# A change to a kernel

A Trainium2 kernel in raw Bass. Each change is traced through the code before it is run; then its result is given, and at the end why.

## The inputs

From the reference program:

~~~python
D_MODEL = 2048
BATCH = 1
SEQ = 128
DEPTH = 4
DEC_BATCH = 1
DEC_SEQ = 256
PAST_LEN = 128
GRID_W = 64
N_MIXERS = 3
N_A = (DEPTH + 2) // 3
N_B = (DEPTH + 1) // 3
N_C = DEPTH // 3
NORM_EPS = 1e-6
MLA_HEADS = 16
QK_NOPE = 128
QK_ROPE = 64
V_HEAD = 128
KV_LORA = 512
MLA_WIDTH = MLA_HEADS * V_HEAD
MLA_NQ = MLA_HEADS * (QK_NOPE + QK_ROPE)
MLA_IN = MLA_NQ + KV_LORA + QK_ROPE + MLA_WIDTH
ROPE_BASE = 10000.0
Q_BLOCK = 128
S5_WIDTH = D_MODEL
S5_GROUP = 16
S5_GROUPS = S5_WIDTH // S5_GROUP
S5_STATE = 64
DT_MIN = 1e-3
DT_MAX = 1e-1
GLA_HEADS = 4
GLA_DK = D_MODEL // 2 // GLA_HEADS
GLA_DV = D_MODEL // GLA_HEADS
GATE_RANK = 16
GATE_NORM = 16.0
GLA_CHUNK = 64
GLA_NK = GLA_HEADS * GLA_DK
GLA_NV = GLA_HEADS * GLA_DV
GLA_IN = 2 * GLA_NK + 2 * GLA_NV + 2 * GATE_RANK
kernel_name = "hybrid_diffusion_mla_s5_gla_step"
~~~

The reference program's inputs, by name, type and shape:

~~~text
x_prompt: float32 [1, 128, 2048]
x_sample: float32 [1, 256, 2048]
cache_mla_ckv: float32 [1, 2, 128, 512]
cache_mla_krope: float32 [1, 2, 128, 64]
state_s5: float32 [1, 1, 2, 128, 64, 2]
state_gla: float32 [1, 1, 2, 4, 256, 512]
c: float32 [1, 2048]
c_ctx: float32 [2048]
ada_w: float32 [4, 2048, 6144]
ada_b: float32 [4, 6144]
norm_pre: float32 [4, 2048]
norm_post: float32 [4, 2048]
mla_w_in: float32 [2, 2048, 5696]
mla_kv_norm: float32 [2, 512]
mla_w_ukv: float32 [2, 512, 4096]
mla_w_out: float32 [2, 2048, 2048]
s5_w_in: float32 [1, 2048, 4096]
s5_a_re: float32 [1, 2, 128, 64]
s5_a_im: float32 [1, 2, 128, 64]
s5_log_dt: float32 [1, 2, 128]
s5_b_re: float32 [1, 2, 128, 64, 16]
s5_b_im: float32 [1, 2, 128, 64, 16]
s5_c_re: float32 [1, 2, 128, 16, 64]
s5_c_im: float32 [1, 2, 128, 16, 64]
s5_d: float32 [1, 2048]
s5_w_glu: float32 [1, 2048, 2048]
s5_b_glu: float32 [1, 2048]
s5_w_out: float32 [1, 2048, 2048]
gla_w_in: float32 [1, 2048, 6176]
gla_w_g2: float32 [1, 2, 16, 1024]
gla_b_g: float32 [1, 2, 1024]
gla_norm: float32 [1, 512]
gla_w_out: float32 [1, 2048, 2048]
~~~

## The kernel

This version passes the check below. Parts that the changes do not touch are left out, as marked.

~~~python
from contextlib import ExitStack
import numpy as np
import concourse.bass as bass
from concourse import mybir
ALU = mybir.AluOpType
ACT = mybir.ActivationFunctionType
AX = mybir.AxisListType
F32 = mybir.dt.float32
U32 = mybir.dt.uint32
F32R = mybir.dt.float32r
P = 128
D = 2048
KT = D // P
CTX, LAT, PAST = 128, 256, 128
TOK = CTX + LAT
# ... lines 16 to 20 left out
GC = 512
HEADS, NOPE, ROPE, VH, LORA = 16, 128, 64, 128, 512
NQ = HEADS * (NOPE + ROPE)
KEYS = CTX + LAT + PAST
SM_SCALE = float(NOPE + ROPE) ** -0.5
ROPE_BASE, GRID_W = 10000.0, 64
SG, SC, SN, ST = 128, 16, 64, 8
SCH = TOK // ST
# ... lines 29 to 35 stand in the diff
    c = {}
    c["ident"] = np.eye(P, dtype=np.float32)
    half = ROPE // 2
    inv = 1.0 / (np.float32(ROPE_BASE) ** (np.arange(0, half, 2, dtype=np.float32) / half))
# ... lines 40 to 43 left out
    for r in range(P):
        d = r % ROPE
        a = ang[d // half].astype(np.float32)[:, d % (half // 2)]
        cos[r], sin[r] = np.cos(a), np.sin(a)
        first = d % half < half // 2
        partner = r + half // 2 if first else r - half // 2
# ... lines 50 to 58 left out
def layer_jobs(layers):
    jobs = []
    for l in layers:
        jobs += {
            0: [(f"q{l}", 8, 384), (f"ckv{l}", 1, GC), (f"krope{l}", 1, ROPE), (f"gate{l}", 4, GC), (f"ukv{l}", 2, GC),
                (f"out{l}", 4, GC)],
            1: [(f"{name}{l}", 4, GC) for name in ("u", "gate", "glu", "out")],
            2: [(f"q{l}", 2, GC), (f"k{l}", 2, GC), (f"v{l}", 4, GC), (f"r{l}", 4, GC), (f"glr{l}", 1, 2 * GRANK),
                (f"out{l}", 4, GC)],
        }[l % 3]
    return jobs
def banks_used(name):
    if name[:3] in ("ckv", "out") or name[0] == "v" or (name[0] == "q" and int(name[1:]) % 3 == 0):
        return NT
    if name[:3] == "glr" or name[:5] == "krope":
        return 1
    if name[:3] == "ukv":
        return 0
    return 4
def ada_after(layers):
    at = {}
    for l in layers:
        if l + 1 < DEPTH:
            hosts = {0: [("q", 8), ("gate", 4)], 1: [("u", 4), ("gate", 4), ("glu", 4)],
                     2: [("q", 2), ("k", 2), ("v", 4), ("r", 4)]}[l % 3]
            for n, (job, g) in enumerate((f"{name}{l}", g) for name, groups in hosts for g in range(groups)):
                at[job, g] = ADA_LAYER * (l + 1) + n
# ... lines 86 to 95 stand in the diff
    return ring
def stage_list(layers):
# ... lines 98 to 102 left out
    names += ["ada.ready"]
    kinds = {0: ("projected", "kv_rstd", "kv_normed", "kv_transposed", "kv_copied", "rotated", "roped", "attended", "split"),
             1: ("projected", "gated_y", "glu", "split"), 2: ("projected", "z0", "z_taken0", "z1", "z_taken1", "abs", "softplus", "log_gates", "attended", "split")}
# ... lines 106 to 110 left out
def build(nc, ins, outs, consts, layers=range(DEPTH)):
    ctx = ExitStack()
    with ctx:
        def sb(name, shape, dt=F32):
# ... lines 115 to 122 stand in the diff
        vecs = sb("vecs", [P, 4, P])
        mod = sb("mod", [P, DEPTH, 48, 2])
        silu_pad = sb("silu_pad", [P, 2 * KT + 30])
        silu_c = silu_pad[:, 0:2 * KT].rearrange("p (k c) -> p k c", c=2)
        small = sb("small", [P, 64])
        arena = sb("arena", [P, ARENA])
        with nc.sbuf_tensor("hT_lo", [P, KT, TOK], F32R) as hT_lo, nc.sbuf_tensor("hT_hi", [P, KT, TOK], F32R) as hT_hi:
            pass
        scratch = sb("scratch", [P, 2 * KT * TOK])
        h32 = scratch[:, 0:KT * TOK].rearrange("p (a b) -> p a b", a=KT)
        ring = ring_order(layers)
        RING = {key: r for r, key in enumerate(ring)}
        ADA_AFTER = ada_after(layers)
# ... lines 136 to 141 stand in the diff
        def view(at, *shape):
            n = int(np.prod(shape))
            assert at + n <= ARENA, (at, shape)
# ... lines 145 to 151 left out
            if len(shape) == 4:
                return v.rearrange("p (a b c d) -> p a b c d", a=shape[0], b=shape[1], c=shape[2])
# ... lines 154 to 160 stand in the diff
        hi_ready = sem("hi_ready")
        lo_ready = sem("lo_ready")
        chunk_used = sem("chunk_used")
# ... lines 164 to 177 left out
        class Stages:
            def __init__(self, eng):
                self.eng, self.n = eng, 0
            def at(self, name):
                assert stage_names[self.n] == name, (stage_names[self.n], name)
                self.eng.drain().then_inc(stage_done, 1)
                self.n += 1
                self.eng.wait_ge(stage_done, 3 * self.n)
        def chunk(name, g, s):
            return DENSE[name, g, s]
        def taken_before(name, g, m):
# ... lines 189 to 251 stand in the diff
        ADA_BEFORE_MIX = 2 * ADA_LAYER + 7
        def pe_ada_part(pe, a, s):
            if s == 0 and a == ADA_BEFORE_MIX + 1:
                pass
            elif s == 0 and a % ADA_LAYER:
                pe_ada_turn(pe, a - 1)
# ... lines 258 to 270 stand in the diff
            for j in range(4):
                at = 8 * (a % ADA_LAYER) + 2 * j
                nc.tensor.matmul(banks[5][:, at:at + 2], ada_rows(a)[:, j * P:(j + 1) * P], ada_pick, start=True, stop=True)
            nc.tensor.drain().then_inc(ada_turned, 1)
        def ada_rows(a):
            n = a % ADA_LAYER
            if a < ADA_LAYER:
# ... lines 278 to 284 stand in the diff
            nc.scalar.drain().then_inc(ada_copied, 1)
        def dve_ada(l):
            nc.vector.wait_ge(ada_turned, ADA_LAYER * (l + 1) + l)
# ... lines 288 to 291 left out
        jobs = layer_jobs(layers)
        def split_chunk(eng, name, g, s):
# ... lines 294 to 325 stand in the diff
            groups = [j[1] for j in jobs if j[0] == name][0]
            for g in range(groups):
# ... lines 328 to 335 stand in the diff
            if eng == "act" and (name, groups - 1) in ADA_AFTER:
                act_ada(ADA_AFTER[name, groups - 1])
        def bank_ready(eng, name, g, m):
            eng.wait_ge(sums_ready, SUMS[name, g] + m + 1)
        def bank_free(eng, m):
            eng.drain().then_inc(bank_taken[m], 1)
        h_splits = {"act": 0, "dve": 0}
        def split_h(eng, quarters=range(4)):
            for q in quarters:
                k = slice(4 * q, 4 * q + 4)
                h_splits[eng] += 1
                if eng == "act":
                    nc.scalar.activation(hT_hi[:, k, :], h32[:, k, :], ACT.Copy)
                    nc.scalar.drain().then_inc(h_hi_ready, 1)
                else:
                    nc.vector.wait_ge(h_hi_ready, h_splits[eng])
                    nc.vector.tensor_tensor(hT_lo[:, k, :], h32[:, k, :], hT_hi[:, k, :], ALU.subtract)
        def act_copy(out, in_):
            return nc.scalar.activation(out, in_, ACT.Copy)
        VEC = {"c_ctx": (0, 0), "c": (0, 16), "b_glu": (0, 32), "d": (0, 48), "norm_pre": (0, 64),
               "norm_post": (1, 0), "gla_b_g": (1, 64), "ada0": (2, 0), "ada1": (3, 0)}
        rows_v = view(0, 4, P)
        def vec(name, at=0, n=16):
            tile_, col = VEC[name]
            return vecs[:, tile_, col + at:col + at + n]
# ... lines 361 to 366 left out
        ckv_hi = hT_hi[:, :, :].rearrange("p a b -> p (a b)")[:, 0:4 * KEYS].rearrange("p (a b) -> p a b", a=4)
        ckv_lo = hT_hi[:, :, :].rearrange("p a b -> p (a b)")[:, 4 * KEYS:8 * KEYS].rearrange("p (a b) -> p a b", a=4)
# ... lines 369 to 455 left out
        def pe_mla(pe, st, l):
# ... lines 457 to 462 left out
            if l + 1 < DEPTH:
                pe_ada_turn(pe, ADA_LAYER * (l + 2) - 1)
# ... lines 465 to 467 left out
            for kt in range(4):
                for t in range(4):
                    nc.tensor.transpose(banks[kt][:, t * P:(t + 1) * P], ckv_sb[:, t, kt * P:(kt + 1) * P], ident[:, :])
            nc.tensor.transpose(banks[4][:, TOK:KEYS], kr_sb[:, 3, :], ident[:, :])
# ... lines 472 to 474 left out
            for j in range(9):
                src = qr[:, j, CTX:TOK] if j < 8 else krT[:, CTX:TOK]
                nc.tensor.matmul(banks[j // 2][:, (j % 2) * LAT:(j % 2 + 1) * LAT], swap_t, src, start=True, stop=True)
# ... lines 478 to 480 left out
        def seen(t):
            return (0, CTX) if t == 0 else (CTX, KEYS)
# ... lines 483 to 487 left out
        probsT_copied = sem("probsT_copied")
        heads_ready = sem("heads_ready")
# ... lines 490 to 496 stand in the diff
            return banks[2 * (h % 2) + (t == 2)][:, 384:512] if t == 0 else banks[2 * (h % 2) + (t == 2)][:, 0:384]
        def copy_piece(eng, l, pair, j):
            unit, copy = {"act": (nc.scalar, act_copy), "dve": (nc.vector, nc.vector.tensor_copy)}[eng]
            if j % 2 != (eng == "dve"):
                return
            unit.wait_ge(kv_ready, 32 * nth(l) + 4 * pair + j + 1)
            if j < 2:
                copy(kT[:, pair % 2, j, :], banks[7][:, :])
            else:
                t = 2 * (j - 2)
                copy(v_sb[:, pair % 2, t:t + 2, :], banks[7][:, :].rearrange("p (a b) -> p a b", a=2))
            unit.drain().then_inc(kv_copied, 1)
        def pe_attention(pe, st, l):
            base = 16 * nth(l)
# ... lines 511 to 535 stand in the diff
                if h >= 2:
                    pe.wait_ge(exps_ready, base + h - 1)
# ... lines 538 to 548 left out
            for h in range(HEADS):
                n, pair, hh = base + h, h // 2, h % 2
                if h + 1 < HEADS:
                    scores(h + 1)
                if pair + 1 < 8:
                    piece(pair + 1, 2 * hh)
# ... lines 555 to 562 left out
                if pair + 1 < 8:
                    piece(pair + 1, 2 * hh + 1)
                pe.wait_ge(probsT_copied, 2 * (n + 1))
                pe.wait_ge(kv_copied, 2 * base + 4 * pair + 4)
# ... lines 567 to 640 left out
        def act_mla(act, st, l):
            def q_write(g):
                for m in range(2):
                    bank_ready(nc.scalar, f"q{l}", g, m)
                    act_copy(qn[:, 2 * g + m, :], banks[m][:, 0:TOK])
# ... lines 646 to 648 left out
            def ckv_write(g):
                for t in range(NT):
                    bank_ready(nc.scalar, f"ckv{l}", g, t)
                    act_copy(ckv_sb[:, t, :], banks[t][:, :])
# ... lines 653 to 655 left out
            def gate_write(g):
                for m in range(4):
                    bank_ready(nc.scalar, f"gate{l}", g, m)
# ... lines 659 to 664 stand in the diff
            nc.scalar.activation(rs, ss, ACT.Sqrt, scale=1.0 / LORA, bias=eps_c)
            st.at(f"mix{l}.projected")
# ... lines 667 to 669 left out
            for kt in range(4):
                act_copy(ckv_hi[:, kt, :], banks[kt][:, :])
# ... lines 672 to 769 left out
        def dve_mla(dve, st, l):
# ... lines 771 to 777 left out
            def krope_write(g):
                bank_ready(nc.vector, f"krope{l}", g, 0)
                nc.vector.tensor_copy(krT[:, 0:TOK], banks[0][:, 0:TOK])
# ... lines 781 to 786 stand in the diff
            nc.vector.reciprocal(rs, rs)
            st.at(f"mix{l}.kv_rstd")
# ... lines 789 to 794 left out
            nc.vector.tensor_copy(krT[:, TOK:KEYS], banks[4][:, TOK:KEYS])
            nc.vector.tensor_copy(kr_sb[:, 0, 0:ROPE], banks[4][:, 0:ROPE])
            for kt in range(4):
                dve.wait_ge(ckv_hi_ready, 4 * nth(l) + kt + 1)
                nc.vector.tensor_tensor(ckv_lo[:, kt, :], banks[kt][:, :], ckv_hi[:, kt, :], ALU.subtract)
            st.at(f"mix{l}.kv_copied")
            st.at(f"mix{l}.rotated")
            for j in range(9):
                dst = qr[:, j, CTX:TOK] if j < 8 else krT[:, CTX:TOK]
                nc.vector.tensor_tensor(rope_tmp[:, j % 2, :], banks[j // 2][:, (j % 2) * LAT:(j % 2 + 1) * LAT], sin_t, ALU.mult)
                nc.vector.tensor_tensor(dst, dst, cos_t, ALU.mult)
                nc.vector.drain()
                nc.vector.tensor_tensor(dst, dst, rope_tmp[:, j % 2, :], ALU.add)
            nc.vector.memset(kr_pad, 0.0)
            nc.vector.drain()
            for hh in range(2):
                rows = slice(hh * ROPE, (hh + 1) * ROPE)
                nc.vector.tensor_copy(kr_pad[rows, hh, :], krT[rows, :])
# ... lines 813 to 906 left out
        def pe_gla(pe, st, l):
# ... lines 908 to 927 left out
            for h in range(GH):
                vh = slice(h * GDV, (h + 1) * GDV)
                for d in range(2):
# ... lines 931 to 953 left out
                    for step, (chain, t, b, first, last) in enumerate(g_steps(d)):
                        rows = slice(b * GCH, (b + 1) * GCH)
                        toks = slice(t * P + b * GCH, t * P + (b + 1) * GCH)
                        if not last:
                            pair = (6, 0)[m % 2]
# ... lines 959 to 986 left out
        def act_gla(act, st, l):
# ... lines 988 to 1017 left out
            for h in range(GH):
                for d in range(2):
# ... lines 1020 to 1031 left out
                    for b_ in range(2):
                        rows = slice(b_ * GCH, (b_ + 1) * GCH)
# ... lines 1034 to 1048 left out
        def dve_gla(dve, st, l):
# ... lines 1050 to 1092 left out
            for h in range(GH):
                for d in range(2):
# ... lines 1095 to 1118 left out
                    for chain, t, bb, first, last in g_steps(d):
# ... lines 1120 to 1123 left out
                        pair = (6, 0)[m % 2]
# ... lines 1125 to 1232 left out
        k_dram = nc.dram_tensor("s5_k_dram", (8, ST, SC, 16, 128), F32, kind="Internal").ap()
        ud_dram = nc.dram_tensor("s5_u_dram", (D, TOK), F32, kind="Internal").ap()
        gate_dram = nc.dram_tensor("s5_gate_dram", (P, KT * TOK), F32, kind="Internal").ap()
        def pool_s5_basics(pool):
            pool.wait_ge(stage_done, after("silu_c"))
            ld = lambda dst, src: nc.gpsimd.dma_start(dst, src).then_inc(s5_loaded, 16)
# ... lines 1239 to 1248 left out
        def pe_s5_basics(pe, st):
# ... lines 1250 to 1267 left out
            for n in range(4):
                r, d = n // 2, n % 2
                for t in range(16):
                    for g2 in range(2):
                        cols = ident[:, :].rearrange("p (a h q) -> p a h q", h=2, q=SC)[:, :, g2, :]
# ... lines 1273 to 1416 left out
        def dve_s5_batch(dve, b):
# ... lines 1418 to 1423 left out
            for d in range(2):
# ... lines 1425 to 1437 left out
                for r in range(2):
                    for g2 in range(2):
                        rows = slice(64 * g2, 64 * g2 + 64)
# ... lines 1441 to 1444 left out
        def dve_s5_kernels(dve, b):
            v = nc.vector
            kw_ = kw[b % 2]
            if b >= 2:
                dve.wait_ge(s5_k_stored[b % 2], 16 * 2 * ST * (b // 2))
# ... lines 1450 to 1506 left out
        def pool_s5_kernels(pool, b):
            pool.wait_ge(s5_k_done, b + 1)
            for j in range(ST):
                for h in range(2):
                    nc.gpsimd.dma_start(k_dram[b, j, :, h::2, :],
# ... lines 1512 to 1514 left out
        s5_gateT = view(0, KT, TOK)
        s5_uT = view(6144, KT, TOK)
        SCE = SCH + 2
        s5_u = view(12800, SG, SCE)
        s5_z = view(12800, KT, TOK)
        s5_gate_back = view(6400, KT, TOK)
        scan_t = view(19200, 2, 2, 2, 64)
        st_rows = view(22272, 256)
        st_out = st_rows
        spare = view(20224, 2048)
# ... lines 1525 to 1537 stand in the diff
        u_in = sem("u_in")
        u_zero = sem("u_zero")
# ... lines 1540 to 1559 left out
        def pool_s5(pool, l):
# ... lines 1561 to 1563 left out
            nc.gpsimd.memset(s5_u[:, :, SCH:SCE], 0.0).then_inc(u_zero, 1)
# ... lines 1565 to 1568 left out
            for rows, col, tok in ((slice(112, 128), SCH, 0), (slice(0, 16), SCH + 1, CTX - 1)):
                at = tok % ST * SCH + tok // ST
                nc.gpsimd.dma_start(s5_u[rows, :, col:col + 1],
                                    ud_dram[:, at:at + 1].rearrange("(g p) c -> p g c", p=SC),
                                    allow_slow_non_contiguous=True).then_inc(u_in, 16)
            for j in range(ST):
                nc.gpsimd.dma_start(s5_u[16 * j:16 * j + 16, :, 0:SCH],
                                    ud_dram[:, j * SCH:(j + 1) * SCH].rearrange("(g p) c -> p g c", p=SC))\
# ... lines 1577 to 1585 left out
        def sp_s5(sp, l):
            sp.wait_ge(x_saved, 16 * parked(l))
            for k in range(16):
                if k == 1:
                    sp.wait_ge(stage_done, after(f"mix{l}.projected"))
                if k >= 4:
                    sp.wait_ge(s_ready, k - 3)
                nc.sync.dma_start(wk[k % 4], wbt_dram[k]).then_inc(wk_in[k % 4], 16)
            for k in range(16):
                if k == 3:
                    sp.wait_ge(s_ready, 13)
                if k >= 4:
                    sp.wait_ge(y_ready, k - 3)
# ... lines 1599 to 1605 stand in the diff
            for name in ("u", "gate"):
                for g in range(4):
# ... lines 1608 to 1613 left out
            nc.tensor.drain().then_inc(h0_turned, 1)
            pe.wait_ge(u_in, 16 * (ST + 2))
# ... lines 1616 to 1625 stand in the diff
                        at = 64 * d + 32 * half
                        nc.tensor.matmul(banks[7][at:at + 32, r * P:(r + 1) * P], hs[half][:, 49 - d, d, r, :], ident[:, :],
                                         start=True, stop=True, skip_group_check=True)
            nc.tensor.drain().then_inc(state_turned, 1)
            st.at(f"mix{l}.gated_y")
            for g in range(4):
                group_sums(pe, f"glu{l}", g, [P] * 4)
            if l + 1 < DEPTH:
                pe_ada_turn(pe, ADA_LAYER * (l + 2) - 1)
            st.at(f"mix{l}.glu")
            pe_spread_gate(pe, l)
            st.at(f"mix{l}.split")
        def pe_contributions(pe, k):
# ... lines 1639 to 1645 left out
            for gi in range(4):
                for d in range(2):
                    for r in range(2):
                        at = (2 * gi + r) * SCE
                        for h in range(2):
                            w0 = (2 * gi + h) * 256 + (2 * d + r) * SN
                            mm = nc.tensor.matmul(banks[2 * (k % 2) + d][64 * h:64 * h + 64, at:at + SCE],
# ... lines 1653 to 1659 stand in the diff
                pe.wait_ge(fwd_taken, 16)
                pe.wait_ge(bwd_taken_late, 8)
            pe.wait_ge(scanned, 1 + k // 8)
            if k >= 2:
                pe.wait_ge(y_copied, k - 1)
            for a in range(2):
                def out(b, h):
                    return banks[2 * (k % 2) + h][64 * b:64 * b + SCH, a * P:(a + 1) * P]
                for d in range(2):
                    for r in range(2):
                        for b in range(2):
                            for h in range(2):
                                rows, gi = slice(64 * h, 64 * h + 64), 2 * b + a
                                nc.tensor.matmul(out(b, h), hs[k // 8][rows, 0:SCH, d, r, 4 * (k % 8) + gi],
                                                 cak[k % 4][rows, d, gi, r, :], start=(d == 0 and r == 0), stop=False,
                                                 skip_group_check=True)
# ... lines 1676 to 1685 stand in the diff
            for j in range(ST):
# ... lines 1687 to 1693 stand in the diff
            def u_write(g):
                for m in range(2):
                    bank_ready(nc.scalar, f"u{l}", g, m)
                    act_copy(s5_uT[:, 4 * g + m, :].rearrange("p (j c) -> p j c", j=ST),
                             banks[m][:, 0:TOK].rearrange("p (c j) -> p j c", j=ST))
# ... lines 1699 to 1709 left out
            for k in range(16):
# ... lines 1711 to 1713 left out
                take_contributions(act_copy, k, 0).then_inc(fwd_taken, 1)
                if k >= 8:
                    take_contributions(act_copy, k, 1).then_inc(bwd_taken_late, 1)
            for k in range(16):
                act.wait_ge(y_ready, k + 1)
# ... lines 1719 to 1725 stand in the diff
                    act_take_outputs(act, k - 1)
            act_take_outputs(act, 15)
# ... lines 1728 to 1730 left out
            def glu_write(g):
                for m in range(4):
                    bank_ready(nc.scalar, f"glu{l}", g, m)
# ... lines 1734 to 1736 left out
            stream("act", f"glu{l}", glu_write)
            st.at(f"mix{l}.glu")
# ... lines 1739 to 1742 left out
        def act_take_outputs(act, k):
            act.wait_ge(y_turned, k + 1)
            nc.scalar.activation(h32[:, k, :].rearrange("p (c j) -> p j c", j=ST),
                                 banks[(4, 6)[k % 2]][:, 0:TOK].rearrange("p (j c) -> p j c", j=ST), ACT.Gelu_apprx_tanh)\
# ... lines 1747 to 1750 left out
        def dve_scan(dve, half):
# ... lines 1752 to 1758 left out
            for s in range(31):
# ... lines 1760 to 1765 left out
                for d in range(2):
                    if s:
                        dve.wait_ge(scan_stepped, 2 * (31 * half + s - 1) + d + 1)
# ... lines 1769 to 1772 left out
                for d in range(2):
                    dve.wait_ge(scan_multiplied, 2 * (31 * half + s) + d + 1)
                    t = [scan_t[:, d, w, 0:segs, :].rearrange("p s (r g) -> p s r g", r=2) for w in range(2)]
                    v.tensor_tensor(t[0], t[0], t[1][:, :, ::-1, :], ALU.add).then_inc(scan_summed, 1)
                for d in range(2):
                    dve.wait_ge(scan_summed, 2 * (31 * half + s) + d + 1)
# ... lines 1779 to 1825 left out
        def pool_program(pool):
# ... lines 1827 to 1831 left out
            for name, src in (("c_ctx", w["c_ctx"].rearrange("(k p) -> k p", p=P)),
# ... lines 1833 to 1838 left out
                tile_, col = VEC[name]
                nc.gpsimd.dma_start(rows_v[col:col + src.shape[0], tile_, :], src).then_inc(inputs_in, 16)
# ... lines 1841 to 1848 left out
            for n in range(2):
                pool.wait_ge(s5_ca_stored[n], 16 * 4 * 4)
                pool.wait_ge(s5_k_stored[n], 16 * 2 * ST * 4)
# ... lines 1852 to 1866 left out
        def pool_mla(pool, l):
# ... lines 1868 to 1878 left out
            pool.wait_ge(stage_done, after(f"mix{l}.kv_copied"))
            nc.gpsimd.dma_start(outs[3][0, j], kr_sb[:, 0, 0:ROPE]).then_inc(stored, 16)
# ... lines 1881 to 1887 stand in the diff
                if l % 3 == 0:
                    w_in = w["mla_w_in"][j]
                    load_job(sp, f"q{l}", 8, w_in, 0, 2 * (NOPE + ROPE))
                    load_job(sp, f"ckv{l}", 1, w_in, NQ)
                    load_job(sp, f"krope{l}", 1, w_in, NQ + LORA, ROPE)
# ... lines 1893 to 1906 stand in the diff
                    load_job(sp, f"q{l}", 2, w_in, 0)
                    load_job(sp, f"k{l}", 2, w_in, GH * GDK)
                    load_job(sp, f"v{l}", 4, w_in, 2 * GH * GDK)
                    load_job(sp, f"r{l}", 4, w_in, 2 * GH * GDK + D)
                    load_job(sp, f"glr{l}", 1, w_in, 2 * GH * GDK + 2 * D, 2 * GRANK)
                    load_job(sp, f"out{l}", 4, w["gla_w_out"][j], 0)
# ... lines 1913 to 1917 left out
_INS = ["x_prompt", "x_sample", "cache_mla_ckv", "cache_mla_krope", "state_s5", "state_gla", "c", "c_ctx",
        "ada_w", "ada_b", "norm_pre", "norm_post", "mla_w_in", "mla_kv_norm", "mla_w_ukv", "mla_w_out",
        "s5_w_in", "s5_a_re", "s5_a_im", "s5_log_dt", "s5_b_re", "s5_b_im", "s5_c_re", "s5_c_im",
        "s5_d", "s5_w_glu", "s5_b_glu", "s5_w_out", "gla_w_in", "gla_w_g2", "gla_b_g", "gla_norm", "gla_w_out"]
_OUTS = [(1, CTX, D), (1, LAT, D), (1, 2, CTX, LORA), (1, 2, CTX, ROPE), (1, 1, 2, SG, SN, 2), (1, 1, 2, GH, GDK, GDV)]
def kernel(**inputs):
# ... lines 1924 to 1930 left out
    outs = [nc.dram_tensor(f"out_{i}", shape, F32, kind="ExternalOutput").ap() for i, shape in enumerate(_OUTS)]
# ... lines 1932 to 1935 left out
~~~

## The check

Each version is built for the chip and then run in the instruction-level simulator with its race detector on. The run must end, and the outputs must be finite and agree with the reference within bounds. A version can fail by a data race, a semaphore race, a deadlock, NaN or inf, wrong values, a read of memory that it has not written, or a refusal by the build. The simulator fills memory that was never written with NaN and refuses most reads of bytes that still belong to an earlier tile. The race detector takes semaphore waits and drains, with what follows from them, as order. Queue order serves between TensorE's matmuls and transposes, except in the row-tile case below; on another engine it does not order a compute instruction's write after an earlier compute instruction's read, whatever the distance. It also counts as data races, when nothing orders them, two engines on one PSUM bank and 32-partition quadrant, reads included; two matmuls from different row tiles of one tiling mode into one bank and quadrant; and two Pool instructions in which different Q7 cores both read or both write the same 16 partitions, the cores being counted from each operand's start partition. A wait on an engine's compute instruction covers its earlier compute instructions. Most reads of SBUF or PSUM bytes last written under another tensor's name are refused, padding included.

## Change 1, to the kernel above

~~~diff
--- before.py
+++ after.py
@@ -29,7 +29,10 @@
 SCX = CTX // ST
 GH, GDK, GDV, GRANK, GCH = 4, 256, 512, 16, 64
 GATE_NORM = 16.0
-ARENA = 22816
+ARENA = 24864
+PART = 2
+PARTS = KT // PART
+SLOTS = 6
 ADA_GROUPS = DEPTH * 12
 ADA_LAYER = 12
 def shape_constants():
@@ -86,10 +89,10 @@
     return at
 def ring_order(layers):
     after_ = ada_after(layers)
-    ring = [("ada", a, s) for a in range(ADA_LAYER) for s in range(4)]
+    ring = [("ada", a, s) for a in range(ADA_LAYER) for s in range(PARTS)]
     for name, groups, _ in layer_jobs(layers):
         for g in range(groups):
-            for s in range(4):
+            for s in range(PARTS):
                 ring.append((name, g, s))
                 if (name, g) in after_:
                     ring.append(("ada", after_[name, g], s))
@@ -115,8 +118,10 @@
             return ctx.enter_context(nc.sbuf_tensor(name, shape, dt))
         def sem(name):
             return ctx.enter_context(nc.semaphore(name))
-        raw = sb("raw", [P, 4, 4, GC])
-        with nc.sbuf_tensor("w_hi", [P, 2, 4, GC], F32R) as w_hi, nc.sbuf_tensor("w_lo", [P, 2, 4, GC], F32R) as w_lo:
+        raw = sb("raw", [P, SLOTS, PART, GC])
+        with nc.sbuf_tensor("w_hi", [P, 2, PART, GC], F32R) as w_hi, nc.sbuf_tensor("w_lo", [P, 2, PART, GC], F32R) as w_lo,\
+                nc.sbuf_tensor("w_hi_more", [P, 2, PART, GC], F32R) as w_hi_more,\
+                nc.sbuf_tensor("w_lo_more", [P, 2, PART, GC], F32R) as w_lo_more:
             pass
         mrow = sb("mrow", [P, 8 * 2 * GC])
         ident = sb("ident", [P, P])
@@ -136,6 +141,7 @@
         dense = [key for key in ring if key[0] != "ada"]
         DENSE = {key: n for n, key in enumerate(dense)}
         groups_ = [key[:2] for key in dense if key[2] == 0]
+        SPLIT_SLOT = [2 * ((4 * g + s // 2) % 2) + s % 2 if name[:3] == "ukv" else n % 2 for n, (name, g, s) in enumerate(dense)]
         SUMS = {key: sum(banks_used(k[0]) for k in groups_[:d]) for d, key in enumerate(groups_)}
         def nth(l):
             return sum(1 for m in layers if m < l and m % 3 == l % 3)
@@ -154,7 +160,7 @@
             return v
         banks = [ctx.enter_context(nc.psum_tensor(f"bank{i}", [P, 512], F32)) for i in range(8)]
         x = view(16384, NT, D)
-        landed = [sem(f"landed{slot}") for slot in range(4)]
+        landed = [sem(f"landed{slot}") for slot in range(SLOTS)]
         ada_used = sem("ada_used")
         ada_copied = sem("ada_copied")
         ada_turned = sem("ada_turned")
@@ -189,63 +195,70 @@
             return sum(banks_used(k[0]) > m for k in groups_[:groups_.index((name, g))])
         def chunk_landed(eng, name, g, s):
             r = RING[name, g, s]
-            eng.wait_ge(landed[r % 4], 16 * (r // 4 + 1))
+            eng.wait_ge(landed[r % SLOTS], 16 * (r // SLOTS + 1))
         def chunk_summed(eng, n):
             name, g, s = dense[n]
-            if s == 3 and banks_used(name):
+            if s == PARTS - 1 and banks_used(name):
                 eng.wait_ge(sums_ready, SUMS[name, g] + banks_used(name))
             else:
-                eng.wait_ge(chunk_used, sum(k[2] < 3 or not banks_used(k[0]) for k in dense[:n + 1]))
+                eng.wait_ge(chunk_used, sum(k[2] < PARTS - 1 or not banks_used(k[0]) for k in dense[:n + 1]))
+        def w_part(n):
+            slot = SPLIT_SLOT[n]
+            return ((w_hi, w_hi_more)[slot // 2][:, slot % 2, :, :], (w_lo, w_lo_more)[slot // 2][:, slot % 2, :, :])
+        def slot_before(n):
+            before = [m for m in range(n) if SPLIT_SLOT[m] == SPLIT_SLOT[n]]
+            return before[-1] if before else None
         def raw_of(name, g, s):
-            return raw[:, RING[name, g, s] % 4, :, :]
+            slot = raw[:, RING[name, g, s] % SLOTS, :, :]
+            return slot.rearrange("p a (b n) -> p (a b) n", b=2) if name == "ada" else slot
         def load_chunk(sp, name, g, s, src, cols):
             r = RING[name, g, s]
-            if r >= 4:
-                before, n, q = ring[r - 4]
+            if r >= SLOTS:
+                before, n, q = ring[r - SLOTS]
                 if before == "ada":
-                    sp.wait_ge(ada_used, 4 * n + q + 1)
+                    sp.wait_ge(ada_used, PARTS * n + q + 1)
                 else:
                     sp.wait_ge(lo_ready, chunk(before, n, q) + 1)
-            nc.sync.dma_start(raw_of(name, g, s)[:, :, 0:cols], src).then_inc(landed[r % 4], 16)
+            nc.sync.dma_start(raw_of(name, g, s)[:, :, 0:cols], src).then_inc(landed[r % SLOTS], 16)
         def load_ada(sp, a, s):
             wv = w["ada_w"][a // ADA_LAYER].rearrange("(s k p) n -> s p k n", k=4, p=P)
-            col = (a % ADA_LAYER) * GC
-            load_chunk(sp, "ada", a, s, wv[s, :, :, col:col + GC], GC)
+            col = (a % ADA_LAYER) * GC + (s % 2) * (GC // 2)
+            load_chunk(sp, "ada", a, s, wv[s // 2, :, :, col:col + GC // 2], GC // 2)
         def load_part(sp, name, g, s, src, cols):
             load_chunk(sp, name, g, s, src, cols)
             if (name, g) in ADA_AFTER:
                 load_ada(sp, ADA_AFTER[name, g], s)
         def load_job(sp, name, groups, weight, col0, cols=GC):
-            load_parts(sp, name, weight, col0, cols, 0, 4 * groups)
+            load_parts(sp, name, weight, col0, cols, 0, PARTS * groups)
         def load_parts(sp, name, weight, col0, cols, first, end):
-            wv = weight.rearrange("(s k p) n -> s p k n", k=4, p=P)
+            wv = weight.rearrange("(s k p) n -> s p k n", k=PART, p=P)
             for n in range(first, end):
-                g, s = n // 4, n % 4
+                g, s = n // PARTS, n % PARTS
                 load_part(sp, name, g, s, wv[s, :, :, col0 + g * cols:col0 + (g + 1) * cols], cols)
         def group_sums(pe, name, g, tiles, cols=GC):
-            for s in range(4):
+            for s in range(PARTS):
                 pe.wait_ge(lo_ready, chunk(name, g, s) + 1)
-                slot = chunk(name, g, s) % 2
+                hi, lo = w_part(chunk(name, g, s))
                 for m in range(banks_used(name)):
                     if s == 0 and taken_before(name, g, m):
                         pe.wait_ge(bank_taken[m], taken_before(name, g, m))
-                    for k in range(4):
-                        kt = 4 * s + k
+                    for k in range(PART):
+                        kt = PART * s + k
                         first, last = kt == 0, kt == KT - 1
                         if tiles is not None:
                             width = tiles[m]
                             at = sum(tiles[:m])
-                            for n, (wp, hp) in enumerate(((w_hi, hT_hi), (w_hi, hT_lo), (w_lo, hT_hi))):
-                                mm = nc.tensor.matmul(banks[m][0:width, 0:TOK], wp[:, slot, k, at:at + width],
+                            for n, (wp, hp) in enumerate(((hi, hT_hi), (hi, hT_lo), (lo, hT_hi))):
+                                mm = nc.tensor.matmul(banks[m][0:width, 0:TOK], wp[:, k, at:at + width],
                                                       hp[:, kt, :], start=(first and n == 0), stop=(last and n == 2))
                         else:
-                            for n, (hp, wp) in enumerate(((hT_hi, w_hi), (hT_hi, w_lo), (hT_lo, w_hi))):
+                            for n, (hp, wp) in enumerate(((hT_hi, hi), (hT_hi, lo), (hT_lo, hi))):
                                 mm = nc.tensor.matmul(banks[m][:, 0:cols], hp[:, kt, m * P:(m + 1) * P],
-                                                      wp[:, slot, k, 0:cols],
+                                                      wp[:, k, 0:cols],
                                                       start=(first and n == 0), stop=(last and n == 2))
-                    if s == 3:
+                    if s == PARTS - 1:
                         mm.then_inc(sums_ready, 1)
-                if s < 3:
+                if s < PARTS - 1:
                     mm.then_inc(chunk_used, 1)
                 if (name, g) in ADA_AFTER:
                     pe_ada_part(pe, ADA_AFTER[name, g], s)
@@ -258,13 +271,14 @@
             elif s == 0 and a:
                 pe.wait_ge(ada_turned, ADA_LAYER * (a // ADA_LAYER) + a // ADA_LAYER)
             chunk_landed(pe, "ada", a, s)
+            quarter, cols = s // 2, slice((s % 2) * (GC // 2), (s % 2 + 1) * (GC // 2))
             for k in range(4):
-                at = 2 * (4 * s + k)
-                mm = nc.tensor.matmul(banks[4][32 * k:32 * k + 32, :], silu_pad[:, at:at + 32], raw_of("ada", a, s)[:, k, :],
-                                      start=(s == 0), stop=(s == 3), skip_group_check=True)
+                at = 2 * (4 * quarter + k)
+                mm = nc.tensor.matmul(banks[4][32 * k:32 * k + 32, cols], silu_pad[:, at:at + 32], raw_of("ada", a, s)[:, k, :],
+                                      start=(s == 0), stop=(quarter == 3), skip_group_check=True)
             mm.then_inc(ada_used, 1)
         def pe_ada(pe, a):
-            for s in range(4):
+            for s in range(PARTS):
                 pe_ada_part(pe, a, s)
         def pe_ada_turn(pe, a):
             pe.wait_ge(ada_copied, a + 1)
@@ -278,7 +292,7 @@
                 return mrow[:, 0:GC]
             return view([(15872 if n < 7 else 22144), (12288 if n < 8 else 19200), (15872 if n < 8 else 22040)][a // ADA_LAYER - 1], GC)
         def act_ada(a):
-            nc.scalar.wait_ge(ada_used, 4 * (a + 1))
+            nc.scalar.wait_ge(ada_used, PARTS * (a + 1))
             if a == ADA_LAYER + 7:
                 nc.scalar.wait_ge(x_saved, 16)
             act_copy(ada_rows(a), banks[4][:, :])
@@ -294,32 +308,33 @@
             cols = [j[2] for j in jobs if j[0] == name][0]
             n = chunk(name, g, s)
             raw_ = raw_of(name, g, s)
+            hi, lo = w_part(n)
             if name[0] == "q" and cols == 384:
                 parts = [(slice(0, 256), 0, NOPE), (slice(256, 384), NOPE, NOPE + ROPE)]
                 src = raw_[:, :, 0:cols].rearrange("p k (h n) -> p k h n", h=2)
-                pick = lambda to, out, a, b: (to[:, n % 2, :, out].rearrange("p k (h n) -> p k h n", h=2), src[:, :, :, a:b])
+                pick = lambda to, out, a, b: (to[:, :, out].rearrange("p k (h n) -> p k h n", h=2), src[:, :, :, a:b])
             elif cols == ROPE:
                 parts = [(slice(d * ROPE, (d + 1) * ROPE), 0, ROPE) for d in range(2)]
-                pick = lambda to, out, a, b: (to[:, n % 2, :, out], raw_[:, :, a:b])
+                pick = lambda to, out, a, b: (to[:, :, out], raw_[:, :, a:b])
             else:
                 parts = [(slice(0, cols), 0, cols)]
-                pick = lambda to, out, a, b: (to[:, n % 2, :, out], raw_[:, :, a:b])
+                pick = lambda to, out, a, b: (to[:, :, out], raw_[:, :, a:b])
             if eng == "act":
                 chunk_landed(nc.scalar, name, g, s)
-                if n >= 2:
-                    chunk_summed(nc.scalar, n - 2)
+                if slot_before(n) is not None:
+                    chunk_summed(nc.scalar, slot_before(n))
                 for part in parts:
-                    dst, src_ = pick(w_hi, *part)
+                    dst, src_ = pick(hi, *part)
                     nc.scalar.activation(dst, src_, ACT.Copy)
                 nc.scalar.drain().then_inc(hi_ready, 1)
             else:
                 nc.vector.wait_ge(hi_ready, n + 1)
                 for part in parts:
-                    dst, src_ = pick(w_lo, *part)
-                    nc.vector.tensor_tensor(dst, src_, pick(w_hi, *part)[0], ALU.subtract)
+                    dst, src_ = pick(lo, *part)
+                    nc.vector.tensor_tensor(dst, src_, pick(hi, *part)[0], ALU.subtract)
                 nc.vector.drain().then_inc(lo_ready, 1)
         def split_next(eng, name, g):
-            n = chunk(name, g, 3) + 1 if name else 0
+            n = chunk(name, g, PARTS - 1) + 1 if name else 0
             if n < len(dense):
                 split_chunk(eng, *dense[n])
         def stream(eng, name, write=None):
@@ -328,8 +343,8 @@
                 split_chunk(eng, name, g, 1)
                 if eng == "act" and (name, g - 1) in ADA_AFTER:
                     act_ada(ADA_AFTER[name, g - 1])
-                split_chunk(eng, name, g, 2)
-                split_chunk(eng, name, g, 3)
+                for s in range(2, PARTS):
+                    split_chunk(eng, name, g, s)
                 split_next(eng, name, g)
                 if write:
                     write(g)
@@ -490,7 +505,8 @@
         heads_done = sem("heads_done")
         def split_pair(eng, l, pair):
             if pair < 8:
-                split_chunk(eng, f"ukv{l}", pair // 4, pair % 4)
+                for half in range(2):
+                    split_chunk(eng, f"ukv{l}", pair // 4, 2 * (pair % 4) + half)
             else:
                 split_next(eng, f"ukv{l}", 1)
         def score_bank(h, t):
@@ -511,25 +527,26 @@
             def piece(pair, j):
                 n = 2 * base + 4 * pair + j
                 if j == 0:
-                    pe.wait_ge(lo_ready, chunk(f"ukv{l}", pair // 4, pair % 4) + 1)
+                    pe.wait_ge(lo_ready, chunk(f"ukv{l}", pair // 4, 2 * (pair % 4) + 1) + 1)
                 if n:
                     pe.wait_ge(kv_copied, n)
-                slot = chunk(f"ukv{l}", pair // 4, pair % 4) % 2
+                parts = [w_part(chunk(f"ukv{l}", pair // 4, 2 * (pair % 4) + half)) for half in range(2)]
+                hi, lo = [[parts[kt // 2][p][:, kt % 2, :] for kt in range(4)] for p in range(2)]
                 if j < 2:
                     for kt in range(4):
-                        for m, (wp, cp) in enumerate(((w_hi, ckv_hi), (w_hi, ckv_lo), (w_lo, ckv_hi))):
-                            mm = nc.tensor.matmul(banks[7][:, 0:KEYS], wp[:, slot, kt, j * 256:j * 256 + P],
+                        for m, (wp, cp) in enumerate(((hi, ckv_hi), (hi, ckv_lo), (lo, ckv_hi))):
+                            mm = nc.tensor.matmul(banks[7][:, 0:KEYS], wp[kt][:, j * 256:j * 256 + P],
                                                   cp[:, kt, :], start=(kt == 0 and m == 0), stop=(kt == 3 and m == 2))
                 else:
                     for t in (2 * (j - 2), 2 * (j - 2) + 1):
                         for kt in range(4):
-                            for m, (cp, wp) in enumerate(((ckv_hi, w_hi), (ckv_hi, w_lo), (ckv_lo, w_hi))):
+                            for m, (cp, wp) in enumerate(((ckv_hi, hi), (ckv_hi, lo), (ckv_lo, hi))):
                                 mm = nc.tensor.matmul(banks[7][:, (t % 2) * 256:(t % 2 + 1) * 256],
                                                       cp[:, kt, t * P:(t + 1) * P],
-                                                      wp[:, slot, kt, :].rearrange("p (h x) -> p h x", h=2)[:, :, NOPE:],
+                                                      wp[kt].rearrange("p (h x) -> p h x", h=2)[:, :, NOPE:],
                                                       start=(kt == 0 and m == 0), stop=(kt == 3 and m == 2))
                     if j == 3:
-                        mm.then_inc(chunk_used, 1)
+                        mm.then_inc(chunk_used, 2)
                 nc.tensor.drain().then_inc(kv_ready, 1)
             def scores(h):
                 pe.wait_ge(kv_copied, 2 * base + 4 * (h // 2) + 2)
@@ -659,6 +676,7 @@
                     nc.scalar.activation(gateT[:, 4 * g + m, :], banks[m][:, 0:TOK], ACT.Silu)
                     bank_free(nc.scalar, m)
             stream("act", f"gate{l}", gate_write)
+            split_chunk("act", f"ukv{l}", 0, 1)
             for t in range(NT):
                 nc.scalar.activation(qn_junk, ckv_sb[:, t, :], ACT.Square, accum_out=ss[:, t:t + 1])
                 nc.scalar.drain()
@@ -781,6 +799,7 @@
                 bank_free(nc.vector, 0)
             stream("dve", f"krope{l}", krope_write)
             stream("dve", f"gate{l}")
+            split_chunk("dve", f"ukv{l}", 0, 1)
             if l + 1 < DEPTH:
                 dve_ada(l + 1)
             st.at(f"mix{l}.projected")
@@ -1525,13 +1544,8 @@
         wk = [spare] + [hT_words[:, n * 2048:(n + 1) * 2048] for n in range(3)]
         cak = [v_.rearrange("p (d g r n) -> p d g r n", d=2, g=4, r=2)
                for v_ in (x_words[:, 0:2048], x_words[:, 2048:4096], x_words[:, 4096:6144], spare)]
-        def other_slot(l, n):
-            at = 4096 * (n // 2) + 2048 * (1 - chunk(f"glu{l}", 0, 0) % 2) + 1024 * (n % 2)
-            return mrow[:, at:at + 1024]
-        def tk(l, n):
-            return other_slot(l, 1 + n).rearrange("p (g n) -> p g n", g=8)
-        def y_cols(l, n):
-            return other_slot(l, 0)[:, 512 * n:512 * n + 512].rearrange("p (j a h q) -> p j a h q", j=ST, a=2, h=2)
+        tk = [mrow[:, 5120 + 1024 * n:6144 + 1024 * n].rearrange("p (g n) -> p g n", g=8) for n in range(3)]
+        y_cols = [mrow[:, 4096 + 512 * n:4608 + 512 * n].rearrange("p (j a h q) -> p j a h q", j=ST, a=2, h=2) for n in range(2)]
         u_parked = sem("u_parked")
         gate_parked = sem("gate_parked")
         gate_back = sem("gate_back")
@@ -1599,7 +1613,7 @@
                 nc.sync.dma_start(cak[k % 4], ca_dram[k // 2, :, :, 4 * (k % 2):4 * (k % 2) + 4, :, :]).then_inc(cak_in[k % 4], 16)
                 if k >= 3:
                     sp.wait_ge(y_ready, k - 2)
-                nc.sync.dma_start(tk(l, k % 3), k_dram[k // 2, :, :, 8 * (k % 2):8 * (k % 2) + 8, :]
+                nc.sync.dma_start(tk[k % 3], k_dram[k // 2, :, :, 8 * (k % 2):8 * (k % 2) + 8, :]
                                   .rearrange("j p g n -> (j p) g n")).then_inc(tk_in[k % 3], 16)
         u_evacuated = sem("u_evacuated")
         def pe_s5(pe, st, l):
@@ -1616,10 +1630,10 @@
             for k in range(16):
                 pe_contributions(pe, k)
             for k in range(16):
-                pe_outputs(pe, l, k)
+                pe_outputs(pe, k)
                 if k:
-                    pe_turn_outputs(pe, l, k - 1)
-            pe_turn_outputs(pe, l, 15)
+                    pe_turn_outputs(pe, k - 1)
+            pe_turn_outputs(pe, 15)
             for half in range(2):
                 for d in range(2):
                     for r in range(2):
@@ -1653,7 +1667,7 @@
                                                   wk[k % 4][:, w0:w0 + SN], s5_u[:, 8 * k + 2 * gi + h, :],
                                                   start=True, stop=True, skip_group_check=True)
             mm.then_inc(s_ready, 1)
-        def pe_outputs(pe, l, k):
+        def pe_outputs(pe, k):
             pe.wait_ge(cak_in[k % 4], 16 * (k // 4 + 1))
             pe.wait_ge(tk_in[k % 3], 16 * (k // 3 + 1))
             if k == 0:
@@ -1676,10 +1690,10 @@
                 for h in range(2):
                     for b in range(2):
                         g = 2 * (2 * b + a) + h
-                        mm = nc.tensor.matmul(out(b, h), s5_u[:, 8 * k + g, 0:SCH], tk(l, k % 3)[:, g, :],
+                        mm = nc.tensor.matmul(out(b, h), s5_u[:, 8 * k + g, 0:SCH], tk[k % 3][:, g, :],
                                               start=False, stop=True, skip_group_check=True)
             mm.then_inc(y_ready, 1)
-        def pe_turn_outputs(pe, l, k):
+        def pe_turn_outputs(pe, k):
             pe.wait_ge(y_copied, k + 1)
             if k >= 2:
                 pe.wait_ge(y_taken, k - 1)
@@ -1687,7 +1701,7 @@
                 for b in range(2):
                     rows = slice(64 * b, 64 * b + SCH)
                     mm = nc.tensor.matmul(banks[(4, 6)[k % 2]][64 * b:64 * b + 64, j * SCH:(j + 1) * SCH],
-                                          y_cols(l, k % 2)[rows, j, :, :, :].rearrange("p a h q -> p (a h q)"),
+                                          y_cols[k % 2][rows, j, :, :, :].rearrange("p a h q -> p (a h q)"),
                                           ident[rows, rows], start=True, stop=True, skip_group_check=True)
             mm.then_inc(y_turned, 1)
         def act_s5(act, st, l):
@@ -1719,7 +1733,7 @@
                 if k >= 2:
                     act.wait_ge(y_turned, k - 1)
                 for h in range(2):
-                    cp = act_copy(y_cols(l, k % 2)[0:64 + SCH, :, :, h, :],
+                    cp = act_copy(y_cols[k % 2][0:64 + SCH, :, :, h, :],
                                   banks[2 * (k % 2) + h][0:64 + SCH, 0:2 * P].rearrange("p (a j q) -> p j a q", a=2, j=ST))
                 cp.then_inc(y_copied, 1)
                 if k:
@@ -1881,7 +1895,7 @@
             pool.wait_ge(stored, 32 * (nth(l) + 1))
         def sp_program(sp):
             for a in range(ADA_LAYER):
-                for s in range(4):
+                for s in range(PARTS):
                     load_ada(sp, a, s)
             for l in layers:
                 j = l // 3
@@ -1893,14 +1907,16 @@
                     load_job(sp, f"gate{l}", 4, w_in, NQ + LORA + ROPE)
                     uk = w["mla_w_ukv"][j].rearrange("(k p) n -> p k n", p=P)
                     for pair in range(8):
-                        load_part(sp, f"ukv{l}", pair // 4, pair % 4, uk[:, :, pair * GC:(pair + 1) * GC], GC)
+                        for half in range(2):
+                            load_part(sp, f"ukv{l}", pair // 4, 2 * (pair % 4) + half,
+                                      uk[:, 2 * half:2 * half + 2, pair * GC:(pair + 1) * GC], GC)
                     load_job(sp, f"out{l}", 4, w["mla_w_out"][j], 0)
                 if l % 3 == 1:
                     load_job(sp, f"u{l}", 4, w["s5_w_in"][j], 0)
                     load_job(sp, f"gate{l}", 4, w["s5_w_in"][j], D)
-                    load_parts(sp, f"glu{l}", w["s5_w_glu"][j], 0, GC, 0, 2)
+                    load_parts(sp, f"glu{l}", w["s5_w_glu"][j], 0, GC, 0, 3)
                     sp_s5(sp, l)
-                    load_parts(sp, f"glu{l}", w["s5_w_glu"][j], 0, GC, 2, 16)
+                    load_parts(sp, f"glu{l}", w["s5_w_glu"][j], 0, GC, 3, 32)
                     load_job(sp, f"out{l}", 4, w["s5_w_out"][j], 0)
                 if l % 3 == 2:
                     w_in = w["gla_w_in"][j]
~~~

### Trace

1. Hunks in order.
- Constants: `ARENA` 22816 to 24864; `PART = 2`, `PARTS = 8`, `SLOTS = 6`.
- `ring_order`: 8 parts per group.
- Buffers: `raw` becomes [P,6,2,512]; `w_hi`, `w_lo` halve; `w_hi_more`, `w_lo_more` are added under `mrow`.
- `SPLIT_SLOT`; `landed` has 6 semaphores.
- Chunk helpers, `load_ada`, `load_parts`, `group_sums`: new part counts, slots and waits.
- `pe_ada_part`, `act_ada`: bank 4 is filled by column halves; `ada_used` counts 8 per group.
- `split_chunk`, `split_next`, `stream`: slots through `w_part`, 8 parts.
- `split_pair`, `piece`: two ukv chunks per pair; `chunk_used` rises by 2.
- `act_mla`, `dve_mla`: one extra split of ukv part 1.
- S5: `tk`, `y_cols` become fixed ranges of `mrow`; calls lose `l`.
- `sp_program`: ukv halves, glu split at 3 of 32.

2. Space. `raw` goes from 4·4·512·4 = 32768 bytes to 6·2·512·4 = 24576. The arena grows by 2048·4 = 8192. The four w tensors take 4·2·2·512·4 = 32768, as the two did, and `mrow` with 8192 words covers them exactly. The net change is 0. Words under `mrow`: `w_hi` 0–2047, `w_lo` 2048–4095, `w_hi_more` 4096–6143, `w_lo_more` 6144–8191. Two more semaphores are taken; the full count is not in the printed lines.

3. Shapes. Dense weights: `"(s k p) n -> s p k n", k=2` gives s = 8, [128,2,cols], matching the raw slot; `kt = 2*s + k` runs 0–15. Ada: the raw slot rearranged with b=2 is [128,4,256], and the source `wv[s // 2, :, :, col:col + 256]` is [128,4,256]. `silu_pad` reaches 2·15+32 = 62, its width. ukv: `uk[:, :, ...]` has 4 k-tiles; half 0 takes 0–1 and half 1 takes 2–3, and `parts[kt // 2][p][:, kt % 2, :]` picks them back in that order.

4. Does ada accumulation in bank 4 survive the column halves? Part 0 writes columns 0–255 in all four quadrants with `start=True`. Part 1 writes columns 256–511 with start false. The Trainium skill's PSUM page states that the start flag clears written bits over the whole 2 KiB bank in the quadrants written, and that a later matmul overwrites where the bit is clear. So part 1 overwrites stale data and parts 3, 5, 7 add to it; parts 2, 4, 6 add to columns 0–255. Quarter 3 ends both. No second start comes before the copy: part 0 of the next group follows `pe_ada_turn`, which waits `ada_copied`, or a wait on `ada_turned`. For group 32 the turn is skipped, its preceding turn lying elsewhere in unchanged code; bank 4's S5 contents are cleared away in the same manner. The values hold.

5. Raw ring. Load r waits for ring[r−6]: `ada_used` at 8n+q+1, or `lo_ready`. The reader waits `landed[r % 6]` at 16·(r//6+1). The initial ada groups occupy r = 0–95; r = 6 waits for ada part 5−5 = 0 of group 0, value 1. Each slot has its own semaphore and no second DMA before consumption, so increments do not mix. ACT's read of a slot precedes DVE's through `hi_ready`, so `lo_ready` covers both readers.

6. Does the order of splits and ada copies deadlock? Take group g+1 in a host job. ACT: part 0 was split early, then part 1, then `act_ada` for g, then part 2. Part 1 needs load r; r−6 is part 6 of g, already split. The ada load just before it needs ada part 5 of g. PE uses that after summing part 5, independently of ACT's later work. `act_ada` needs all 8 ada parts of g; PE issues the eighth right after part 7 of g. PE at g+1 part 0 sums first, then waits `ada_copied`; ACT reaches that copy having only needed part 7 of g summed. Part 2 then needs part 0 summed. No cycle. For a job's last group the closing `act_ada` serves.

7. Split slots outside ukv. Every group has 8 chunks, so group starts are even, and slot n%2 has predecessor n−2, except for `out` parts 0 and 1 right behind ukv (step 9). For the last part `chunk_summed` uses `sums_ready`; for others `chunk_used` counts `k[2] < 7`, which matches `if s < PARTS - 1: mm.then_inc(chunk_used, 1)`. DVE's low write follows `hi_ready`, whose producer waited on PE's last read, so it is ordered too.

8. ukv. Pair 0 uses slots 0, 1; pair 1 uses 2, 3; pair 2 returns to 0, 1. Part 0 comes from `split_next` of gate, part 1 from the added calls on both engines, keeping `hi_ready` at n+1 in dense order. Part 1's slot 1 was last used by gate's part 7, guarded by `sums_ready`. Pairs 1–7 come through `split_pair`, whose call sites are left out but unchanged. `piece` waits for `lo_ready` of the second half, which covers the first.

9. The increment by 2. Each ukv chunk counts 1 in `chunk_summed`, 16 in all; PE adds 2 at j = 3 of eight pairs, also 16. With c the count before ukv, pair 2 half 0 waits c+1 and half 1 waits c+2; both are met by pair 0's last matmul. All increments come from PE in order. Is the operand legal? The Trainium skill's overview says compute semaphores increment by 1, its stated contrast being DMA's 16; it does not state that an engine's larger increment is refused. This stays a small risk. At the end, `out` part 0 has slot 0, predecessor pair 6 half 0, and part 1 has pair 6 half 1. Pair 7's slots 2, 3 are not touched by `out`.

10. S5 scratch. `y_cols` covers words 4096–5119 and `tk` 5120–8191, wholly inside the more-tensors. Does any glu split overwrite it? glu slots 0, 1 lie in words 0–4095, so no. Layer 0's last ukv readers precede it: SP passes `after("mix1.projected")` before any `tk` load, and that stage needs drains on three engines. A `tk` reload waits `y_ready` k−2, the last reader of slot k%3. `y_cols` is rewritten after `y_turned` k−1. Both are written as `mrow` before being read as `mrow`; layer 3 writes `w_hi_more` before reading it. `tk` writes all 128 partitions; `y_cols` writes 0–111, and its readers use 0–47 and 64–111.

11. glu preload. Three parts with their ada parts are six ring entries. Their predecessors are gate group 3 parts 5, 6, 7 and their ada parts, all consumed without S5's DMAs. So SP reaches `sp_s5`. Part 3 onward waits for glu part 0's split and later consumption, after SP has issued S5's loads. 3 to 32 completes four groups of 8.

12. Weighing. No printed line gives a fault. The riskiest new access is ada part 1's write to bank 4 without start, closed by `start=(s == 0)` clearing the whole bank in each quadrant. Remaining doubts are the increment of 2 and left-out users of `mrow` or `raw`. The forecast is a pass.

Verdict before the run: it passes the check (chance of passing: 84 in 100).

### Result

The version passed the check. It also gave the right result on a Trainium2 chip.

## Why change 1 passed

A near version deadlocked:

~~~text
DeadlockException: Deadlock detected!
simulate(): machine quiescent with 56 timeline(s) still parked — deadlock:
  core 0 I-21626: parked on SemWait { wait: SyncWait { sync_type: semaphore, id: 192, ant_name: Some("s_ready"), wait_mode: sem_ge_imm, wait_value: Some(1), wait_reg: None }, receive_overhead_ns: 8 }
  core 0 I-26400: parked on SemWait { wait: SyncWait { sync_type: semaphore, id: 192, ant_name: Some("s_ready"), wait_mode: sem_ge_imm, wait_value: Some(1), wait_reg: None }, receive_overhead_ns: 7 }
[cut]
~~~

From that version to this one:

~~~diff
--- before.py
+++ after.py
@@ -276,5 +276,5 @@
                 at = 2 * (4 * quarter + k)
                 mm = nc.tensor.matmul(banks[4][32 * k:32 * k + 32, cols], silu_pad[:, at:at + 32], raw_of("ada", a, s)[:, k, :],
-                                      start=(quarter == 0), stop=(quarter == 3), skip_group_check=True)
+                                      start=(s == 0), stop=(quarter == 3), skip_group_check=True)
             mm.then_inc(ada_used, 1)
         def pe_ada(pe, a):
@@ -1915,7 +1915,7 @@
                     load_job(sp, f"u{l}", 4, w["s5_w_in"][j], 0)
                     load_job(sp, f"gate{l}", 4, w["s5_w_in"][j], D)
-                    load_parts(sp, f"glu{l}", w["s5_w_glu"][j], 0, GC, 0, 4)
+                    load_parts(sp, f"glu{l}", w["s5_w_glu"][j], 0, GC, 0, 3)
                     sp_s5(sp, l)
-                    load_parts(sp, f"glu{l}", w["s5_w_glu"][j], 0, GC, 4, 32)
+                    load_parts(sp, f"glu{l}", w["s5_w_glu"][j], 0, GC, 3, 32)
                     load_job(sp, f"out{l}", 4, w["s5_w_out"][j], 0)
                 if l % 3 == 2:
~~~

The riskiest place is the glu preload in `sp_program`. For layer 1, `ada_after` puts an ada part behind every glu part, so three preloaded parts make six ring entries, exactly `SLOTS`. Their predecessors are gate group 3 parts 5, 6, 7 with their ada parts. PE and the splits consume these before S5 needs any of SP's loads.

The near version preloaded four parts, eight entries. The seventh reuses glu part 0's slot, which the early split frees. The eighth, ada part 3 of group 32, reuses the slot of ada part 0, so `sp.wait_ge(ada_used, PARTS * n + q + 1)` asks for 257. PE gives that increment only in `group_sums(pe, f"glu{l}", g, [P] * 4)`, after the contributions and outputs. Those need `wk`, `cak` and `tk`, which SP issues in `sp_s5`, behind that wait. SP and PE wait on each other; the message shows two timelines still at `s_ready` value 1, which PE's first contribution would have raised (likely ACT and DVE).

The line `load_parts(sp, f"glu{l}", w["s5_w_glu"][j], 0, GC, 0, 3)` prevents this. The other line that differs, `start=(s == 0)`, plays no part in the deadlock: by the code, `quarter == 0` would let part 1 clear the bits that part 0 set, so part 2 would overwrite columns 0–255 instead of adding to them, a fault of values that this run did not reach a comparison to show. The rule comes from the code: loads queued ahead of `sp_s5` may reuse only slots freed without S5's own loads.

The trace in hindsight. The forecast was right. Step 11 decided it: six ring entries, predecessors consumed without S5's DMAs, later parts loaded only after `sp_s5`. It did not try a fourth part, which would have shown how tight the bound is, and step 12 ranked the bank 4 write as riskier. Step 5 writes 5−5 where the code gives r − SLOTS = 6 − 6, and the part it names, 0, is right. The result settles step 9's doubt over `mm.then_inc(chunk_used, 2)`: the build, the simulator and the chip run accepted it. It also settles the semaphore total left open in step 2. Step 8 rested on `split_pair` call sites that are left out, and step 4 on the unprinted turn before group 32.

To carry over. When a ring's chunk size or slot count changes, walk every load queued ahead of a phase back by the number of slots, interleaved entries included, and check that its predecessor is consumed without that phase's own loads.
